# A change to a kernel

A Trainium2 kernel in raw Bass. Each change is traced through the code before it is run; then its result is given, and at the end why.

## The inputs

From the reference program:

~~~python
D_MODEL = 1024
BATCH = 1
SEQ = 256
DEPTH = 2
HEAD_DIM = 64
MOBA_HEADS = 8
MOBA_BLOCK = 256
MOBA_TOPK = 3
SB_HEADS = 8
MLA_HEADS = 8
MLA_Q_LORA = 256
MLA_KV_LORA = 128
MLA_NOPE = 64
MLA_ROPE = 32
MLA_V = 64
MLA_QK = MLA_NOPE + MLA_ROPE
ROPE_THETA = 500000.0
PARTIAL_ROT = HEAD_DIM // 4
Q_BLOCK = 128
D_FF = 2816
N_BRANCH = 3
BRANCH_W = 512
N_SUB = 3
EPS = 1e-6
MOBA_W = MOBA_HEADS * HEAD_DIM
SB_W = SB_HEADS * HEAD_DIM
SPLIT_1 = 3 * MOBA_W
SPLIT_2 = SPLIT_1 + 3 * SB_W
SPLIT_3 = SPLIT_2 + MLA_Q_LORA
SPLIT_4 = SPLIT_3 + MLA_KV_LORA
SPLIT_5 = SPLIT_4 + MLA_ROPE
N_IN = SPLIT_5 + N_BRANCH * D_MODEL
ROPE_THETA_2 = 10000.0
NORM_EPS = 1e-6
BIG = 1e9
NSA_HEADS = 8
NSA_KV_GROUPS = 2
NSA_HEADS_PER_GROUP = NSA_HEADS // NSA_KV_GROUPS
CMP_BLOCK = 32
CMP_STRIDE = 16
CMP_HIDDEN = 256
SLC_BLOCK = 64
SLC_TOPK = 16
WINDOW = 512
NSA_WIDTH = NSA_HEADS * HEAD_DIM
NSA_KV_WIDTH = NSA_KV_GROUPS * HEAD_DIM
DIFF_HEADS = 4
DIFF_QK_WIDTH = DIFF_HEADS * 2 * HEAD_DIM
def setup_inputs(seed=0):
    out = dict(first_inputs(seed))
    for name, value in second_inputs(seed + 1).items():
        if name != "x":
            out[name + "_2"] = value
    return out
def setup_inputs(seed=0):
    import zlib
    import numpy as np
    out = dict(_drawn_inputs(seed))
    spreads = {}
    factors = {'mla_q_norm': 4.281,
     'cmp_pos_k_2': 25.289,
     'cmp_k_w2_2': 2.675,
     'cmp_pos_v_2': 5.178,
     'diff_lq1_2': 4.712,
     'diff_lk1_2': 8.0,
     'diff_lq2_2': 3.483,
     'diff_lk2_2': 8.0,
     'diff_subln_2': 4.208,
     'sgu_norm_2': 8.0,
     'b_merge_2': 8.0,
     'sgu_b_2': 3.443,
     'ffn_norm_2': 2.92}
    for name, (base, spread) in spreads.items():
        noise = np.random.default_rng([zlib.crc32(name.encode()), seed]).standard_normal(out[name].shape)
        drawn = base * np.exp(spread * noise) if base else spread * noise
        out[name] = __import__('jax').numpy.asarray(drawn.astype(out[name].dtype))
    for name, factor in factors.items():
        out[name] = (out[name] * factor).astype(out[name].dtype)
    return out
~~~

## The kernel

This version passes the check below. Parts that the changes do not touch are left out, as marked.

~~~python
import math
from collections import Counter
from contextlib import ExitStack, contextmanager
import numpy as np
import concourse.bass as bass
from concourse import mybir
F32 = mybir.dt.float32
F32R = mybir.dt.float32r
I32 = mybir.dt.int32
ALU = mybir.AluOpType
ACT = mybir.ActivationFunctionType
AX = mybir.AxisListType
P = 128
S = 256
D = 1024
KD = D // P
DEPTH = 2
# ... lines 18 to 21 left out
TW = 2048
RING = 3
# ... lines 24 to 35 left out
ADA_PER_SUB = 24
ADA_UNITS = DEPTH * 3 * ADA_PER_SUB
# ... lines 38 to 66 left out
LAYER1 = {
# ... lines 68 to 95 left out
    "tile_used": 75, "ug_ready": 1, "vq_ready": 1, "vr_ready": 1, "vs_ready": 1, "vsum_ready": 1, "wt_ready":
# ... lines 97 to 107 left out
class Tally:
    def __init__(self, eng, sems):
        self.eng, self.sems, self.n, self.loops = eng, sems, Counter(), []
# ... lines 111 to 116 left out
    def counts(self, name):
        self.n[name] += 1
        return self.sems[name], UNIT.get(name, 1)
    def next(self, name, k=1):
        self.n[name] += k
        return self.sems[name], self.value(name, self.n[name])
    def nth(self, name, n):
        assert n >= 1, (name, n)
        return self.sems[name], self.value(name, n)
    @contextmanager
    def loop(self, count, per):
        before = Counter(self.n)
        with self.eng.Fori(0, count) as turn:
            self.loops.append((turn, per))
            yield turn
            self.loops.pop()
        for name in set(self.n) | set(per):
            made = self.n[name] - before[name]
            assert made in (0, per.get(name, 0)), (name, made)
            if made or not self.loops:
                self.n[name] = before[name] + per.get(name, 0) * count
def build(nc, w, ada, xin, cin, posin, const_in, block1_in, par1_in, block2_in, norms2_in, final_in, out):
    ctx = ExitStack()
    with ctx:
        def sb(name, shape, dt=F32):
            return ctx.enter_context(nc.sbuf_tensor(name, [P] + list(shape), dt))
        raw = sb("raw", [RING, TW])
        whi = sb("whi", [RING, TW], F32R)
# ... lines 145 to 152 left out
        ff = sb("ff", [4, S])
        adat = sb("adat", [2, D])
        cact = sb("cact", [D])
        merged = sb("merged", [KD, S])
        set_a = sb("set_a", [20, S])
        set_b = sb("set_b", [12, S])
        bufA = sb("bufA", [2, 384])
        bufB = sb("bufB", [2, 384])
# ... lines 161 to 163 left out
        tables2 = sb("tables2", [2, S])
        const = sb("const", [N_CONST])
        blk = sb("blk", [max(N_BLOCK1, N_BLOCK2)])
        par1_all = sb("par1_all", [DEPTH * N_PAR1])
        par1 = sb("par1", [N_PAR1])
        norms2_all = sb("norms2_all", [DEPTH * 16])
# ... lines 170 to 175 left out
        modc = sb("modc", [3, 24])
# ... lines 177 to 189 left out
        ps = ctx.enter_context(nc.psum_tensor("ps", [P, 8, 512], F32))
        def c(name, rows=P):
            a, b = CONSTS[name]
            return const[0:rows, a:b]
# ... lines 194 to 205 left out
        g_row = set_b[:, 4:8, :].rearrange("p c s -> p (c s)")
        h32 = merged
        H_BANK = (6, 7, 0, 1)
        final_row = adat[:, 0, :]
        ident = c("ident")
        stat = ps[:, 6, :].rearrange("p (c s) -> p c s", c=2)
        names = ["raw_full0", "raw_full1", "raw_full2", "hi_ready", "lo_ready", "tile_used",
                 "ada_full0", "ada_full1", "ada_used", "c_ready", "block1_over", "gt_ready", "first_used",
# ... lines 214 to 222 left out
                 "ct_ready", "ct_out", "rstd_ready", "vsum_ready", "ug_ready", "vr_ready", "oh_ready", "ol_ready",
                 "vs_ready", "sg_ready", "gh_pre", "gh_ready", "gl_ready", "lam_pre", "lam_exp",
                 "ang_ready", "tab_ready", "mix_done", "part_ready",
                 "xb32_ready", "hx_ready", "vq_ready", "odt_ready", "wt_ready"]
# ... lines 227 to 233 stand in the diff
        s_blk1 = ctx.enter_context(nc.semaphore("s_blk1"))
        s_blk2 = ctx.enter_context(nc.semaphore("s_blk2"))
        s_fnorm = ctx.enter_context(nc.semaphore("s_fnorm"))
        s_final = ctx.enter_context(nc.semaphore("s_final"))
        s_out = ctx.enter_context(nc.semaphore("s_out"))
        block = ctx.enter_context(nc.Block())
# ... lines 240 to 244 left out
        vb = set_b[:, 8:12, :].rearrange("p (t c) s -> p t (c s)", t=2)
        vm = set_a[:, 16:20, :].rearrange("p (t c) s -> p t (c s)", t=2)
        def q_sb(h, lo, hi):
            return set_b[64 * (h % 2):64 * (h % 2) + 64, h // 2, lo:hi]
        def k_sb(h, lo, hi):
            return set_b[64 * (h % 2):64 * (h % 2) + 64, 4 + h // 2, lo:hi]
# ... lines 251 to 254 left out
        pos_in = bufC[:, 0, 0:S].bitcast(I32)
        cq_raw = set_a[:, 12:15, :]
        kr = merged[64:96, 7, :]
        gs = ff[:, :, :]
        a32 = ff[:, 2:4, :]
        gate_sum = set_b[:, 0:2, :]
        up_sum = set_b[:, 2:4, :]
# ... lines 262 to 270 left out
        pcT = merged[0:N_CMP, :, :].rearrange("p a (b t) -> p (a b) t", b=2)
# ... lines 272 to 274 left out
        u_act = set_a[:, 0:4, :]
        vg = set_a[:, 4:8, :].rearrange("p (t c) s -> p t (c s)", t=2)
        hid = bufC[0:32, 0, 0:256]
# ... lines 278 to 288 stand in the diff
                self.turns, self.values, self.pair_units = turns, values, pair_units
                self.rows, self.double_turn, self.fused = rows, double_turn, fused
        def head_values(v, h, kb):
# ... lines 292 to 298 left out
                       lambda u: (64 * (u // 2 % 2), 64 * (u // 2 % 2) + 64), True)
        diff = Instance(q_sb, k_sb, 8, HD ** -0.5, 4, lambda u, kb: vb[:, kb, 128 * u:128 * u + 128], 1,
                        lambda u: (0, 128), False, fused=True)
# ... lines 302 to 314 stand in the diff
                    sp.wait_ge(sems["lo_ready"], turn * RING + j + 1)
                    sp.dma_start(raw[:, j, :], w[bass.ds(turn * RING + (RING + j), 1), :, :]
                                 .rearrange("a p n -> p (a n)")).then_inc(sems[f"raw_full{j}"], 16)
            for i in range(4):
                t, at = i // 2, slice(i % 2 * 512, i % 2 * 512 + 512)
                sp.wait_ge(s_final, i + 1)
                sp.dma_start(out[:, t, at], res[:, t, at]).then_inc(s_out, 16)
            sp.wait_ge(s_out, 64)
        @block.tensor
        def _(pe):
            T = Tally(pe, sems)
# ... lines 326 to 328 left out
            def blocks(out_ap, pairs, start=True, stop=True, skip=False):
                last = None
                for i, (sh, sl, mh, ml) in enumerate(pairs):
# ... lines 332 to 336 left out
            def tile():
                slot = T.n["lo_ready"] % RING
# ... lines 339 to 349 left out
            def features(bank, slot, width=256, nk=KD, chunks=2):
                if fresh_h[0]:
                    for k in range(KD):
                        pe.wait_ge(*T.next("h_ready"))
                        for i in range(chunks):
                            col = k * width + i * P
                            last = blocks(ps[:, bank, i * S:(i + 1) * S],
                                          [(whi[:, slot, col:col + P], wlo[:, slot, col:col + P],
# ... lines 358 to 361 left out
                for i in range(chunks):
                    last = blocks(ps[:, bank, i * S:(i + 1) * S],
                                  [(whi[:, slot, k * width + i * P:k * width + (i + 1) * P],
# ... lines 365 to 367 left out
            def tokens(bank, slot):
                for t in range(2):
                    last = blocks(ps[:, bank, t * S:(t + 1) * S],
                                  [(hhi[:, k, t * P:(t + 1) * P], hlo[:, k, t * P:(t + 1) * P],
                                    whi[:, slot, k * S:(k + 1) * S], wlo[:, slot, k * S:(k + 1) * S])
# ... lines 373 to 378 left out
                last.then_inc(*T.counts("tile_used"))
# ... lines 380 to 511 left out
                last.then_inc(*T.counts("tile_used"))
# ... lines 513 to 515 left out
            def output_projection(gate=None):
                def rows(slot, lower, c, t):
                    return blocks(ps[:, 2 * t + c, :],
                                  [(hhi[:, 4 * lower + k, t * P:(t + 1) * P], hlo[:, 4 * lower + k, t * P:(t + 1) * P],
                                    whi[:, slot, k * 512:(k + 1) * 512], wlo[:, slot, k * 512:(k + 1) * 512])
# ... lines 521 to 525 left out
                    rows(slot, 0, c_, 1).then_inc(*T.counts("tile_used"))
# ... lines 527 to 534 left out
                    rows(slot, 1, c_, 1).then_inc(*T.counts("tile_used"))
                turn_rows()
            def features_wide(bank, slot):
                order = [(i, k) for k in range(KD) for i in range(2)] if fresh_h[0] else \
                    [(i, k) for i in range(2) for k in range(KD)]
                for i, k in order:
# ... lines 541 to 543 left out
                    mm(ps[:, bank + i, :].rearrange("p (a s) -> p a s", a=2), whi[:, slot, col:col + P],
# ... lines 545 to 556 left out
                    features_wide(bank, slot).then_inc(*T.counts("tile_used"))
            def down(parity, first=False, end=False, gate=None):
# ... lines 559 to 562 left out
                for c_ in range(2):
                    for t in range(2):
                        last = blocks(ps[:, 2 * t + c_, :],
                                      [(yhi[:, parity, cc, t * P:(t + 1) * P], ylo[:, parity, cc, t * P:(t + 1) * P],
                                        whi[:, slot, cc * D + c_ * 512:cc * D + (c_ + 1) * 512],
                                        wlo[:, slot, cc * D + c_ * 512:cc * D + (c_ + 1) * 512]) for cc in range(2)],
# ... lines 569 to 571 left out
                last.then_inc(*T.counts("tile_used"))
            def ffn(gate=None):
# ... lines 574 to 576 left out
                with T.loop((NJ - 3) // 2, FFN_BODY):
                    for parity in (1, 0):
                        gate_up()
                        down(parity)
                gate_up()
                down(1)
# ... lines 583 to 595 stand in the diff
                        pe.wait_ge(*T.nth("pj_out", T.n["fills"] - 1))
                        rotate(c1("perm_moba"), set_a[:, 2 * i - 2:2 * i, :], ps[:, 6, :])
                project("tokens")
                pe.wait_ge(*T.nth("pj_out", T.n["fills"] - 1))
# ... lines 600 to 603 left out
                def beside_moba(s):
                    if s < 4:
                        project("features")
                    elif s < 6:
                        project("tokens")
                    elif s == 6:
                        project("features")
                    elif s == 7:
                        slot = tile()
                        features(open_fill(), slot, width=128, chunks=1).then_inc(*T.counts("tile_used"))
# ... lines 614 to 617 left out
                def beside_sticks(s):
                    if s == 0:
                        slot = tile()
                        bank = open_fill()
                        blocks(ps[0:96, bank, 0:S], [(whi[:, slot, k * 96:(k + 1) * 96],
                                                      wlo[:, slot, k * 96:(k + 1) * 96],
                                                      hhi[:, k, :], hlo[:, k, :]) for k in range(KD)])\
                            .then_inc(*T.counts("tile_used"))
# ... lines 626 to 632 left out
                    elif s in (1, 3, 6, 7):
# ... lines 634 to 636 left out
                    elif s == 2:
                        slot = tile()
                        wait_h(3)
                        for i in range(4):
                            bank = open_fill()
                            for j in range(2):
                                col = (2 * i + j) * MLA_QK
                                last = blocks(ps[0:96, bank, j * S:(j + 1) * S],
                                              [(whi[:, slot, k * 768 + col:k * 768 + col + MLA_QK],
# ... lines 646 to 648 left out
                            last.then_inc(*T.counts("tile_used" if i == 3 else "part_ready"))
                        pe.wait_ge(*T.nth("pj_out", T.n["fills"] - 4))
                        rotate(c1("perm_mla")[64:96, 64:128], kr, ps[64:128, 6, 0:S])
                    elif s == 4:
                        slot = tile()
                        for i in range(4):
                            bank = open_fill()
                            for j in range(2):
                                col = (2 * i + j) * P
                                last = blocks(ps[:, bank, j * S:(j + 1) * S],
                                              [(whi[:, slot, col:col + P], wlo[:, slot, col:col + P],
# ... lines 660 to 670 left out
                            last.then_inc(*T.counts("tile_used" if t == 1 else "part_ready"))
# ... lines 672 to 697 left out
            with T.loop(DEPTH, LAYER2) as layer:
                pe.wait_ge(s_blk2, layer * 16 + 16)
# ... lines 700 to 711 left out
                    tokens(open_fill(), slot).then_inc(*T.counts("tile_used"))
# ... lines 713 to 715 left out
                features(open_fill(), slot, width=128, chunks=1).then_inc(*T.counts("tile_used"))
# ... lines 717 to 734 left out
                        last.then_inc(*T.counts("tile_used"))
# ... lines 736 to 838 left out
        def _(act):
            T = Tally(act, sems)
            A = nc.scalar.activation
            def split_high():
                k = T.n["hi_ready"]
                slot = k % RING
                act.wait_ge(*T.next(f"raw_full{slot}"))
                if k - (RING - 1) >= 1:
                    act.wait_ge(*T.nth("tile_used", k - (RING - 1)))
                A(whi[:, slot, :], raw[:, slot, :], ACT.Copy).then_inc(*T.counts("hi_ready"))
            def split_ahead():
                if T.n["hi_ready"] < T.n["tile_used"] + RING:
# ... lines 851 to 854 left out
                    act.wait_ge(*T.next("tile_used"))
                else:
                    T.n["tile_used"] += 1
# ... lines 858 to 860 left out
            def take(dst, scale=1.0, rows=P):
                A(dst, taken(rows).rearrange("p (a s) -> p a s", a=2) if len(dst.shape) == 3 else taken(rows),
                  ACT.Copy, scale=scale).then_inc(*T.counts("pj_out"))
# ... lines 864 to 901 left out
            def unit_rows(order):
                for t, c_ in order:
                    x_square(t, c_)
                    if (t, c_) == (0, 1):
                        row_root(x_sums, 0, 2, r_x, T.counts("x_rms"))
                row_root(x_sums, 1, 3, r_x, T.counts("x_rms"), "xsq_ready")
                act.drain()
                A(unit_x[:, 1, side(0)], x[:, 1, side(0)], ACT.Copy, scale=r_x[:, 1:2]).then_inc(*T.counts("u1_ready"))
# ... lines 910 to 937 left out
            def pair_taken(dst, n_units):
                T.n["o_ready"] += n_units
                act.wait_ge(*T.nth("o_ready", T.n["o_ready"]))
                A(dst, ps[:, 3, 0:S], ACT.Copy).then_inc(*T.counts("yhi_ready"))
# ... lines 942 to 949 left out
            def turned(ins, u, o0):
# ... lines 951 to 954 left out
                A(bufC[:, u % 2, :], ps[:, bank, 0:384], ACT.Copy).then_inc(*T.counts("pt_ready"))
# ... lines 956 to 970 left out
            def sticks(n, beside):
                r0, o0 = T.n["r_ready"], T.n["o_ready"]
                for s in range(HEADS + 3):
                    split_ahead()
                    if 2 <= s <= HEADS + 1:
# ... lines 976 to 979 left out
                        A(bufC[:, u % 2, :], bufA[:, u % 2, :], ACT.Exp).then_inc(*T.counts("w_ready"))
# ... lines 981 to 1014 left out
            def merged_part(half):
                act.wait_ge(*T.nth("m_free", T.n["gates"] // 2 - 1 + half))
                A(hhi[:, 4 * half:4 * half + 4, :], merged[:, 4 * half:4 * half + 4, :], ACT.Copy, scale=0.5)\
# ... lines 1018 to 1030 left out
            def last_tile_done(more):
                if more is None:
                    split_ahead()
                else:
                    with act.If(more):
                        split_ahead()
            def ffn(plain, more=None):
                def gate_up():
# ... lines 1039 to 1041 left out
                    A(gate_sum, ps[:, 4:6, S:2 * S], ACT.Copy).then_inc(*T.counts("gb_ready"))
# ... lines 1043 to 1045 left out
                    act.wait_ge(*T.next("tile_used"))
                    A(up_sum, ps[:, 6:8, S:2 * S], ACT.Copy).then_inc(*T.counts("ub_ready"))
# ... lines 1048 to 1050 left out
                with T.loop((NJ - 3) // 2, FFN_BODY):
                    for _ in range(2):
                        gate_up()
                        tile_done(False)
                gate_up()
                use_ln_exp()
                last_tile_done(more)
# ... lines 1058 to 1078 stand in the diff
                    tile_done()
                    take(set_a[:, 2 * i:2 * i + 2, :])
                for i in range(2):
                    tile_done()
                    take(va[:, :, i * S:(i + 1) * S])
                def beside_moba(s):
# ... lines 1085 to 1087 left out
                    if s < 4:
                        take(set_b[:, 2 * s:2 * s + 2, :], scale=HD ** -0.5 if s < 2 else 1.0)
                    elif s < 6:
                        take(vb[:, :, (s - 4) * S:(s - 3) * S])
                    elif s == 6:
                        take(cq_raw[:, 0:2, :])
                    else:
                        A(cq_raw[:, 2, :], taken()[:, 0:S], ACT.Copy).then_inc(*T.counts("pj_out"))
                attend(moba, 0, beside_moba)
                def beside_sticks(s):
                    if s == 0:
# ... lines 1099 to 1102 left out
                        A(kr, ps[64:96, 4 + T.n["pj_out"] % 2, 0:S], ACT.Copy).then_inc(*T.counts("pj_out"))
                        for i in range(3):
                            act.wait_ge(*T.next("t2_ready"))
                            A(smallhi[:, i * S:(i + 1) * S], set_a[:, 4 + i, :], ACT.Copy)\
                                .then_inc(*T.counts("hh_ready"))
                    elif s in (1, 3, 5, 6, 7, 8):
                        merge_step({1: 0, 3: 1, 5: 2, 6: 0, 7: 1, 8: 2}[s], 0, s // 6, True)
                    elif s == 2:
# ... lines 1111 to 1116 left out
                    elif s == 4:
# ... lines 1118 to 1136 left out
            with T.loop(DEPTH, LAYER2) as layer:
                sublayer_begin(norms2[:, 0:8])
                act.wait_ge(s_blk2, layer * 16 + 16)
# ... lines 1140 to 1164 left out
                def aux(dst, src):
                    act.wait_ge(*T.next("aux_ready"))
                    A(dst, src, ACT.Copy).then_inc(*T.counts("aux_out"))
# ... lines 1168 to 1171 left out
                for kind in range(2):
                    act.wait_ge(*T.next("xb32_ready"))
                    A(smallhi[:, 0:480], xb32, ACT.Copy).then_inc(*T.counts("hx_ready"))
# ... lines 1175 to 1188 left out
                A(merged[0:N_CMP, :, :].rearrange("p a b -> p (a b)"), ps[0:N_CMP, 0:4, :].rearrange("p a b -> p (a b)"),
                  ACT.Copy).then_inc(*T.counts("ct_out"))
# ... lines 1191 to 1231 left out
                for half in range(2):
                    for k in range(3):
                        merge_step(k, 1, half)
                    if half == 0:
                        act.wait_ge(*T.next("gh_pre"))
                        A(yhi[:, 0, :, :], set_b[:, 0:4, :], ACT.Copy).then_inc(*T.counts("gh_ready"))
# ... lines 1238 to 1241 left out
                ffn(True, layer < DEPTH - 1)
        @block.vector
        def _(v):
            T = Tally(v, sems)
            tt, ts, stt = nc.vector.tensor_tensor, nc.vector.tensor_scalar, nc.vector.scalar_tensor_tensor
# ... lines 1247 to 1253 left out
            def split_low():
                slot = T.n["lo_ready"] % RING
                v.wait_ge(*T.next("hi_ready"))
                tt(wlo[:, slot, :], raw[:, slot, :], whi[:, slot, :].bitcast(F32), ALU.subtract)\
                    .then_inc(*T.counts("lo_ready"))
            def tile_done(wait=True):
                if T.n["lo_ready"] < T.n["tile_used"] + RING:
                    split_low()
                if wait:
                    v.wait_ge(*T.next("tile_used"))
                else:
                    T.n["tile_used"] += 1
            def ada_unit(out_ap):
                slot = T.n["ada_used"] % 2
                v.wait_ge(*T.next(f"ada_full{slot}"))
                nc.vector.tensor_tensor_reduce(adat[:, slot, :], adat[:, slot, :], cact[:, :], 1.0, 0.0,
                                               ALU.mult, ALU.add, out_ap).then_inc(*T.counts("ada_used"))
            def shift_scale(s):
                v.drain()
                tt(modf[:, s, 0:16], modc[:, s, 0:16], p1("ada_b", 24 * s, 16), ALU.add)
                v.drain()
                stt(out=modf[:, s, 8:16], in0=modf[:, s, 8:16], scalar=1.0, in1=p1("norm_pre", 8 * s, 8),
                    op0=ALU.add, op1=ALU.mult)
                v.drain()
            def gate_of(s, weight):
                v.drain()
                tt(modf[:, s, 16:24], modc[:, s, 16:24], p1("ada_b", 24 * s + 16, 8), ALU.add)
                v.drain()
                stt(out=modf[:, s, 16:24], in0=modf[:, s, 16:24], scalar=1.0, in1=p1("norm_post", 8 * s, 8),
                    op0=ALU.add, op1=ALU.mult)
                if weight != 1.0:
                    v.drain()
                    ts(modf[:, s, 16:24], modf[:, s, 16:24], weight, None, ALU.mult)
# ... lines 1287 to 1294 left out
            def add_result(t, ready):
                v.drain()
                v.wait_ge(*T.next(ready))
                for c_ in range(2):
                    last = stt(out=x[:, t, side(c_)], in0=res[:, t, side(c_)], scalar=r_res[:, t:t + 1],
                               in1=x[:, t, side(c_)], op0=ALU.mult, op1=ALU.add)
                    if (t, c_) != (1, 1):
                        last.then_inc(*T.counts("x_ready"))
            def add_plain(t, c_, done):
                v.wait_ge(*T.next(done))
# ... lines 1305 to 1315 stand in the diff
                    ts(unit_x[:, t, side(c_)], x[:, t, side(c_)], r_x[:, t:t + 1], None, ALU.mult)\
                        .then_inc(*T.counts("u_ready"))
            def take_gate():
                v.wait_ge(*T.next("grow_out"))
                nc.vector.tensor_copy(g_row, ps[:, 4:6, :].rearrange("p b s -> p (b s)"))
            def sublayer_end(plain, dones):
                if plain:
                    for i, (t, c_) in enumerate(((0, 0), (1, 0), (0, 1), (1, 1))):
                        add_plain(t, c_, dones[i])
                else:
                    for name in dones:
                        T.n[name] += 1
                    v.drain()
                    gated(0, 0)
                    gated(1, 0)
                    gated(0, 1)
# ... lines 1332 to 1337 stand in the diff
                    v.wait_ge(*T.next("t2_ready"))
                    nc.vector.tensor_copy(hhi[:, m, :], h32[:, m, :])
                    v.drain()
                    tt(hlo[:, m, :], h32[:, m, :], hhi[:, m, :].bitcast(F32), ALU.subtract)\
                        .then_inc(*T.counts("h_ready"))
                split_low()
# ... lines 1344 to 1347 left out
            def rope(dst, src, rot, cos, sin, scratch):
# ... lines 1349 to 1352 left out
                tt(dst, dst, scratch, ALU.add).then_inc(*T.counts("rope_done"))
                v.drain()
            rot6 = ps[:, 6, :].rearrange("p (c s) -> p c s", c=2)
            def masks(ins, u, e0):
# ... lines 1357 to 1361 left out
                for i, (a, b, m) in enumerate(((0, 128, c("negmask")[:, 128:256]), (128, 384, c("negmask")))):
                    last = nc.vector.tensor_tensor_reduce(bufA[:, u % 2, a:b], ps[:, bank, a:b], m, -ins.scale, 3e38,
                                                          ALU.add, ALU.min, nmax[:, u % 2, i:i + 1])
                last.then_inc(*T.counts("sm_ready"))
            def norms(ins, u, factor):
# ... lines 1367 to 1373 left out
                elif ins.fused and u % 2:
                    ts(r, r, lam[:, 4:5], None, ALU.mult)
                    v.drain()
                for i, (a, b) in enumerate(((0, 128), (128, 384))):
                    if ins.fused and u % 2:
                        last = stt(out=bufB[:, 0, a:b], in0=bufB[:, 1, a:b], scalar=r[:, i:i + 1],
                                   in1=bufB[:, 0, a:b], op0=ALU.mult, op1=ALU.add)
                    else:
                        last = ts(bufB[:, u % 2, a:b], bufB[:, u % 2, a:b], r[:, i:i + 1], None, ALU.mult)
                if not ins.fused or u % 2:
                    last.then_inc(*T.counts("p_ready"))
            def pair_low(n, pair):
                v.wait_ge(*T.next("yhi_ready"))
                tt(ylo[:, n % 2, pair, :], ps[:, 3, 0:S],
                   yhi[:, n % 2, pair, :].bitcast(F32), ALU.subtract).then_inc(*T.counts("y_ready"))
# ... lines 1389 to 1404 left out
            def sticks(n, beside):
                w0 = T.n["w_ready"]
                for s in range(HEADS + 3):
# ... lines 1408 to 1419 left out
                    if 1 <= s <= HEADS:
                        u = s - 1
                        v.wait_ge(*T.next("l_ready"))
                        stt(out=bufB[:, u % 2, :], in0=bufA[:, u % 2, :], scalar=0.0, in1=bufB[:, u % 2, :],
                            op0=ALU.max, op1=ALU.add).then_inc(*T.counts("sp_ready"))
# ... lines 1425 to 1429 left out
            def merge_step(k, n, half, later=False):
# ... lines 1431 to 1443 left out
                else:
                    stt(out=gs[:, :, :], in0=gs[:, :, :], scalar=1.0, in1=branch, op0=ALU.add, op1=ALU.mult)
                    v.drain()
                    tt(m, m, gs[:, :, :], ALU.add).then_inc(*T.counts("m_free"))
# ... lines 1448 to 1474 left out
            def last_tile_done(more):
                if more is None:
                    split_low()
                else:
                    apart()
                    with v.If(more):
                        split_low()
            def ffn(ada_units=0, ada_if=None, after=lambda: None, more=None, plain=False):
                chunk = [0]
                modulations = modc[:, :, :].rearrange("p a b -> p (a b)")
# ... lines 1485 to 1487 left out
                def ada(step, turn=None, count=ada_units):
# ... lines 1489 to 1501 left out
                    else:
                        apart()
                        with v.If(ada_if):
                            units()
                def gate_up():
# ... lines 1507 to 1509 left out
                    tt(gate_sum, gate_sum, ps[:, 4:6, 0:S], ALU.add).then_inc(*T.counts("ga_ready"))
# ... lines 1511 to 1513 left out
                    tt(up_sum, up_sum, ps[:, 6:8, 0:S], ALU.add).then_inc(*T.counts("ua_ready"))
# ... lines 1515 to 1522 left out
                    tt(ylo[:, parity, 0:2, :], a32, yhi[:, parity, 0:2, :].bitcast(F32), ALU.subtract)\
# ... lines 1524 to 1526 left out
                ada(0)
                gate_up()
                tile_done(False)
                ada(1)
                extra = {3: ADA_BESIDE_1, 2: ADA_BESIDE_2, 0: {}}[ada_units]
                with T.loop((NJ - 3) // 2, {**FFN_BODY, **extra}) as turn:
                    for i in range(2):
                        gate_up()
                        tile_done(False)
                        ada(2 + i, turn)
                after()
                gate_up()
                last_tile_done(more)
                T.n["tile_used"] += 1
                ada(10, count=2)
                if not plain:
# ... lines 1543 to 1586 stand in the diff
            with T.loop(DEPTH, LAYER1) as layer:
                nc.vector.tensor_copy(par1[:, :], par1_all[:, bass.ds(layer * N_PAR1, N_PAR1)])
                shift_scale(0)
                new_gain()
                ts(gate_b[:, 0:24], p1("b_gate"), 0.5, None, ALU.mult)
# ... lines 1592 to 1597 stand in the diff
                        rope(set_a[:, 2 * i - 2:2 * i, :], set_a[:, 2 * i - 2:2 * i, :], rot6, over(cos1, 2),
                             over(sin1, 2), rstd[:, :, :])
                tile_done(False)
                rope(set_a[:, 6:8, :], set_a[:, 6:8, :], rot6, over(cos1, 2), over(sin1, 2), rstd[:, :, :])
# ... lines 1602 to 1612 left out
                def beside_sticks(s):
                    if s == 0:
# ... lines 1615 to 1618 left out
                        for i in range(3):
                            g = p1("q_norm", i, 1) if i < 2 else p1("kv_norm")
                            stt(out=set_a[:, 4 + i, :], in0=cq_raw[:, i, :], scalar=g, in1=rstd[:, i // 2, :],
                                op0=ALU.mult, op1=ALU.mult).then_inc(*T.counts("t2_ready"))
                        v.drain()
                        for i in range(3):
                            v.wait_ge(*T.next("hh_ready"))
                            tt(smalllo[:, i * S:(i + 1) * S], set_a[:, 4 + i, :],
                               smallhi[:, i * S:(i + 1) * S].bitcast(F32), ALU.subtract)\
                                .then_inc(*T.counts("h_ready"))
                    elif s in (1, 3, 5, 6, 7, 8):
# ... lines 1630 to 1632 left out
                    elif s == 2:
# ... lines 1634 to 1638 left out
                    elif s == 4:
# ... lines 1640 to 1654 left out
                ffn(ada_units=2, ada_if=layer < DEPTH - 1, after=lambda: (gate_of(2, 0.5), new_gate()))
            v.nop().then_inc(*T.counts("block1_over"))
            v.wait_ge(*T.next("tab_ready"))
            cos2, sin2 = tables2[:, 0, :], tables2[:, 1, :]
            with T.loop(DEPTH, LAYER2) as layer:
                nc.vector.tensor_copy(norms2[:, :], norms2_all[:, bass.ds(layer * 16, 16)])
                nc.vector.tensor_copy(lam[:, 6:8], c("lam_init")[:, bass.ds(layer * 2, 2)])
# ... lines 1662 to 1664 left out
                v.wait_ge(s_blk2, layer * 16 + 16)
# ... lines 1666 to 1717 left out
                tt(l15, l15, over(cml[:, 0, :], N_CMP, 2), ALU.subtract).then_inc(*T.counts("cs_ready"))
# ... lines 1719 to 1734 left out
                def beside_nsa(s):
                    if s in (3, 5, 7, 9):
                        q_ = set_b[:, s - 3:s - 1, :]
# ... lines 1738 to 1743 left out
                def beside_diff(s):
# ... lines 1745 to 1747 left out
                    elif s < 10:
# ... lines 1749 to 1751 left out
                tt(rsum[:, 0, :], esum[:, :, 0], esum[:, :, 1], ALU.add).then_inc(*T.counts("vsum_ready"))
                T.n["sq_ready"] += 2
                split_low()
# ... lines 1755 to 1760 left out
                for t in range(2):
                    last = ts(vg[:, t, :], vg[:, t, :], rsum[:, 0, t:t + 1], None, ALU.mult)
                last.then_inc(*T.counts("vs_ready"))
                for i in range(4):
                    v.wait_ge(*T.next("oh_ready"))
                    last = stt(out=ylo[:, 1, i, :], in0=odt[:, i, :], scalar=lam[:, 5:6],
                               in1=yhi[:, 1, i, :].bitcast(F32), op0=ALU.mult, op1=ALU.subtract)
# ... lines 1768 to 1770 left out
                for g in range(4):
                    stt(out=set_b[:, g, :].rearrange("p (n t) -> p n t", n=2),
                        in0=sg[:, g, :].rearrange("p (n t) -> p n t", n=2), scalar=c2("sgu_norm")[:, g:g + 1],
                        in1=over(c2("sgu_b")[:, g * P:(g + 1) * P], 2), op0=ALU.mult, op1=ALU.add)
                v.drain()
                v.wait_ge(*T.next("ug_ready"))
                tt(set_b[:, 0:4, :], set_b[:, 0:4, :], u_act, ALU.mult).then_inc(*T.counts("gh_pre"))
                v.drain()
                for half in range(2):
                    for k in range(3):
                        merge_step(k, 1, half)
                    if half == 0:
                        v.wait_ge(*T.next("gh_ready"))
                        tt(ylo[:, 0, :, :], set_b[:, 0:4, :], yhi[:, 0, :, :].bitcast(F32), ALU.subtract)\
# ... lines 1785 to 1789 left out
                ffn(more=layer < DEPTH - 1, plain=True)
            v.drain()
            v.wait_ge(s_fnorm, 16)
            v.wait_ge(*T.nth("u1_ready", T.n["u_ready"] // 3))
            for t in range(2):
                for c_ in range(2):
# ... lines 1796 to 1809 stand in the diff
                    g.dma_start(adat[:, i, :], ada[bass.ds(turn * 2 + (18 + i), 1), :, :]
                                .rearrange("a p n -> p (a n)")).then_inc(sems[f"ada_full{i}"], 16)
            g.wait_ge(sems["ada_used"], ADA_UNITS - 16)
            g.dma_start(final_row, final_in.partition_broadcast(P)).then_inc(s_fnorm, 16)
            g.wait_ge(sems["block1_over"], 1)
            for l in range(DEPTH):
                if l:
                    g.wait_ge(sems["mix_done"], l)
# ... lines 1818 to 1820 left out
                g.affine_select(out=wt, in_=wt, compare_op=ALU.is_ge, fill=0.0, base=0, pattern=[[0, 4], [1, P]],
                                channel_multiplier=-1).then_inc(sems["wt_ready"], 1)
PI2 = (6.28125, 2029.0 / 2 ** 20, 2 * math.pi - 6.28125 - 2029.0 / 2 ** 20)
ROUND = 1.5 * 2.0 ** 23
def constants():
# ... lines 1826 to 1832 left out
    put(c, CONSTS, "inv1024", 1.0 / D)
# ... lines 1834 to 1843 left out
    put(c, CONSTS, "invf", inv[i % half][:, None])
    put(c, CONSTS, "rsign", np.where(i % HD < half, -1.0, 1.0)[:, None])
    put(c, CONSTS, "lam_init", np.array([v for l in range(DEPTH)
                                         for v in (0.8 - 0.6 * math.exp(-0.3 * l), 1 - (0.8 - 0.6 * math.exp(-0.3 * l)))]))
# ... lines 1848 to 1855 left out
    def rotation(n_rot, size, start):
        h = n_rot // 2
        fr = np.power(f(500000.0), -np.arange(0, n_rot, 2, dtype=f) / f(n_rot)).astype(f)
        ang = (np.arange(S, dtype=f)[:, None] * fr[None, :]).astype(f)
        cos, sin = np.cos(ang).astype(f).T, np.sin(ang).astype(f).T
# ... lines 1861 to 1953 left out
def kernel(**inputs):
# ... lines 1955 to 1958 left out
    ada = inp["ada_w"].reshape(DEPTH, D, 3 * ADA_PER_SUB, P).transpose(0, 2, 3, 1).reshape(ADA_UNITS, P, D)
# ... lines 1960 to 1991 left out
~~~

## The check

Each version is built for the chip and then run in the instruction-level simulator with its race detector on. The run must end, and the outputs must be finite and agree with the reference within bounds. A version can fail by a data race, a semaphore race, a deadlock, NaN or inf, wrong values, a read of memory that it has not written, or a refusal by the build. The simulator fills memory that was never written with NaN and refuses most reads of bytes that still belong to an earlier tile. The race detector takes semaphore waits and drains, with what follows from them, as order. Queue order serves between TensorE's matmuls and transposes, except in the row-tile case below; on another engine it does not order a compute instruction's write after an earlier compute instruction's read, whatever the distance. It also counts as data races, when nothing orders them, two engines on one PSUM bank and 32-partition quadrant, reads included; two matmuls from different row tiles of one tiling mode into one bank and quadrant; and two Pool instructions in which different Q7 cores both read or both write the same 16 partitions, the cores being counted from each operand's start partition. A wait on an engine's compute instruction covers its earlier compute instructions. Most reads of SBUF or PSUM bytes last written under another tensor's name are refused, padding included.

## Change 1, to the kernel above

~~~diff
--- before.py
+++ after.py
@@ -227,7 +227,7 @@
         sems = {n: ctx.enter_context(nc.semaphore(n)) for n in names}
         s_load = ctx.enter_context(nc.semaphore("s_load"))
         s_x = ctx.enter_context(nc.semaphore("s_x"))
-        s_first = [ctx.enter_context(nc.semaphore(f"s_first{i}")) for i in range(4)]
+        s_first = [ctx.enter_context(nc.semaphore(f"s_first{i}")) for i in range(16)]
         s_c = ctx.enter_context(nc.semaphore("s_c"))
         s_const = ctx.enter_context(nc.semaphore("s_const"))
         s_pos = ctx.enter_context(nc.semaphore("s_pos"))
@@ -278,11 +278,12 @@
         gT = bufC[0:32, 1, 0:256]
         xb32 = bufA[:, :, :].rearrange("p a b -> p (a b)")[:, 0:480]
         cmpl = bufB[:, 0, 0:240]
-        first_ada = [raw[:, i // 2, (i % 2) * D:(i % 2 + 1) * D] for i in range(6)]
+        first_ada = [raw[:, 1 + i // 2, (i % 2) * D:(i % 2 + 1) * D] for i in range(4)]
         first_ada += [t.rearrange("p a s -> p (a s)") for t in
-                      (set_b[:, 0:4, :], set_b[:, 4:8, :], set_b[:, 8:12, :], set_a[:, 8:12, :], set_a[:, 12:16, :],
-                       set_a[:, 16:20, :], merged[:, 0:4, :], merged[:, 4:8, :], ff[:, :, :])]
-        first_ada += [adat[:, 1, :]]
+                      (set_b[:, 0:4, :], set_b[:, 4:8, :], set_b[:, 8:12, :], set_a[:, 16:20, :],
+                       merged[:, 0:4, :], merged[:, 4:8, :], ff[:, :, :])]
+        first_ada += [adat[:, 0, :], adat[:, 1, :]]
+        first_ada += [first_ada[2], first_ada[3], first_ada[4]]
         class Instance:
             def __init__(self, q, k, units, scale, turns, values, pair_units, rows, double_turn, fused=False):
                 self.q, self.k, self.units, self.scale = q, k, units, scale
@@ -302,13 +303,16 @@
         @block.sync
         def _(sp):
             sp.dma_start(cact[:, :], cin.partition_broadcast(P)).then_inc(s_c, 16)
-            for i in range(0, 4):
-                sp.dma_start(first_ada[i], ada[i]).then_inc(s_first[i // 4], 16)
-            sp.dma_start(x[:, :, :], xin).then_inc(s_x, 16)
-            for i in range(8, 12):
-                sp.dma_start(first_ada[i], ada[i]).then_inc(s_first[i // 4], 16)
-            for j in range(RING):
-                sp.wait_ge(sems["first_used"], 2 * j + 2)
+            for i in (0, 3):
+                sp.dma_start(first_ada[i], ada[i]).then_inc(s_first[i], 16)
+            sp.dma_start(raw[:, 0, :], w[0]).then_inc(sems["raw_full0"], 16)
+            for i in (6, 9, 12):
+                sp.dma_start(first_ada[i], ada[i]).then_inc(s_first[i], 16)
+            for i in (13, 14, 15):
+                sp.wait_ge(sems["first_used"], i - 10)
+                sp.dma_start(first_ada[i], ada[i]).then_inc(s_first[i], 16)
+            for j, used in ((1, 2), (2, 15)):
+                sp.wait_ge(sems["first_used"], used)
                 sp.dma_start(raw[:, j, :], w[j]).then_inc(sems[f"raw_full{j}"], 16)
             with sp.Fori(0, N_TILES // RING - 1) as turn:
                 for j in range(RING):
@@ -583,13 +587,13 @@
                 down(0, end=True, gate=gate)
                 turn_rows()
             pe.wait_ge(s_const, 16)
-            pe.wait_ge(s_blk1, 32)
             turn_rows()
             with T.loop(DEPTH, LAYER1):
                 fresh_h[0] = True
                 ffn(0)
                 fresh_h[0] = True
                 free6[0] = None
+                pe.wait_ge(s_blk1, 32)
                 for i in range(4):
                     project("features")
                     if i:
@@ -1058,21 +1062,23 @@
                 T.n["tile_used"] += 1
                 last_tile_done(more)
                 sublayer_end(plain, ("bank_done", "bank_done", "bank_done", "tile_used"))
-            act.dma_start(pos_in, posin.partition_broadcast(P)).then_inc(s_pos, 16)
             act.dma_start(const[:, :], const_in).then_inc(s_const, 16)
-            for i in (*range(4, 8), *range(12, 16)):
-                act.dma_start(first_ada[i], ada[i]).then_inc(s_first[i // 4], 16)
+            for i in (1, 2, 4, 5, 7, 8, 10, 11):
+                act.dma_start(first_ada[i], ada[i]).then_inc(s_first[i], 16)
             act.wait_ge(s_const, 16)
             act.wait_ge(s_c, 16)
             A(cact[:, :], cact[:, :], ACT.Silu).then_inc(*T.counts("c_ready"))
-            act.wait_ge(*T.next("ang_ready"))
-            A(tables2[:, :, :], tables2[:, :, :], ACT.Sin).then_inc(*T.counts("tab_ready"))
             use_ln_exp()
             unit_rows(((0, 0), (1, 0), (0, 1)))
             split_high()
-            split_high()
-            with T.loop(DEPTH, LAYER1):
+            act.wait_ge(*T.next("ang_ready"))
+            A(tables2[:, :, :], tables2[:, :, :], ACT.Sin).then_inc(*T.counts("tab_ready"))
+            T.n["hi_ready"] += 1
+            with T.loop(DEPTH, LAYER1) as layer:
                 sublayer_begin(modf[:, 0, 8:16], modf[:, 0, 0:8])
+                with act.If(layer < 1):
+                    act.wait_ge(sems["raw_full1"], 16)
+                    A(whi[:, 1, :], raw[:, 1, :], ACT.Copy).then_inc(sems["hi_ready"], 1)
                 ffn(False)
                 sublayer_begin(modf[:, 1, 8:16], modf[:, 1, 0:8])
                 for i in range(4):
@@ -1305,11 +1311,12 @@
                 last = tt(x[:, t, side(c_)], x[:, t, side(c_)], ps[:, 2 * t + c_, :], ALU.add)
                 if (t, c_) != (1, 1):
                     last.then_inc(*T.counts("x_ready"))
-            def unit_rows():
+            def square_last():
                 v.drain()
                 last = x[:, 1, side(1)]
                 nc.vector.tensor_tensor_reduce(res[:, 1, side(1)], last, last, 1.0, 0.0, ALU.mult, ALU.add,
                                                x_sums[:, 1, 1:2]).then_inc(*T.counts("xsq_ready"))
+            def unit_rows():
                 for t, c_ in ((0, 0), (0, 1), (1, 1)):
                     if (t, c_) != (0, 1):
                         v.wait_ge(*T.next("x_rms"))
@@ -1332,6 +1339,7 @@
                     add_result(0, "ga_rms")
                     gated(1, 1)
                     add_result(1, "gb_rms")
+                square_last()
                 unit_rows()
             def sublayer_begin():
                 for m in range(KD):
@@ -1543,44 +1551,20 @@
                     take_gate()
                 sublayer_end(plain, ("bank_done", "bank_done", "bank_done", "tile_used"))
             v.wait_ge(s_const, 16)
-            v.wait_ge(s_pos, 16)
-            posf, ang, kf = bufA[:, 0, 0:S], bufA[:, 1, 0:S], bufB[:, 0, 0:S]
-            nc.vector.tensor_copy(posf, pos_in[:, :])
-            v.drain()
-            ts(ang, posf, c("invf"), None, ALU.mult)
-            v.drain()
-            for i, quarter in enumerate((0.25, 0.0)):
-                ts(kf, ang, 1.0 / (2 * math.pi), quarter, ALU.mult, ALU.add)
-                v.drain()
-                ts(kf, kf, ROUND, ROUND, ALU.add, ALU.subtract)
-                v.drain()
-                r = tables2[:, i, :]
-                stt(out=r, in0=kf, scalar=-PI2[0], in1=ang, op0=ALU.mult, op1=ALU.add)
-                v.drain()
-                stt(out=r, in0=kf, scalar=-PI2[1], in1=r, op0=ALU.mult, op1=ALU.add)
-                v.drain()
-                stt(out=r, in0=kf, scalar=-PI2[2], in1=r, op0=ALU.mult, op1=ALU.add)
-                v.drain()
-                if i == 0:
-                    ts(r, r, math.pi / 2, None, ALU.add)
-                else:
-                    ts(r, r, c("rsign"), None, ALU.mult)
-                v.drain()
-                last = ts(r, r, -3.1415925, 3.1415925, ALU.max, ALU.min)
-            last.then_inc(*T.counts("ang_ready"))
             v.wait_ge(*T.next("c_ready"))
             for i in range(16):
-                if i % 4 == 0:
-                    v.wait_ge(s_first[i // 4], 64)
-                if i == 4:
+                v.wait_ge(s_first[i], 16)
+                nc.vector.tensor_tensor_reduce(first_ada[i], first_ada[i], cact[:, :], 1.0, 0.0, ALU.mult, ALU.add,
+                                               modc[:, 0, i:i + 1]).then_inc(*T.counts("first_used"))
+                if i == 3:
                     v.wait_ge(s_x, 16)
                     for j in range(3):
                         v.nop().then_inc(*T.counts("x_ready"))
-                nc.vector.tensor_tensor_reduce(first_ada[i], first_ada[i], cact[:, :], 1.0, 0.0, ALU.mult, ALU.add,
-                                               modc[:, 0, i:i + 1]).then_inc(*T.counts("first_used"))
-            unit_rows()
-            split_low()
-            v.wait_ge(s_blk1, 32)
+                    square_last()
+                elif i == 9:
+                    split_low()
+                elif i == 11:
+                    unit_rows()
             v.wait_ge(s_load, 16 * N_LOADS)
             cos1, sin1 = tables[:, 0, :], tables[:, 1, :]
             cosm, sinm = tables[64:96, 2, :], tables[64:96, 3, :]
@@ -1592,6 +1576,7 @@
                 sublayer_begin()
                 ffn(ada_units=3, after=lambda: (gate_of(0, 0.5), new_gate(), shift_scale(1), new_gain()))
                 sublayer_begin()
+                v.wait_ge(s_blk1, 32)
                 for i in range(4):
                     tile_done(False)
                     if i:
@@ -1796,14 +1781,48 @@
                     tt(res[:, t, side(c_)], unit_x[:, t, side(c_)], final_row[:, side(c_)], ALU.mult).then_inc(s_final, 1)
         @block.gpsimd
         def _(g):
+            g.dma_start(x[:, :, :], xin).then_inc(s_x, 16)
+            g.dma_start(pos_in, posin.partition_broadcast(P)).then_inc(s_pos, 16)
             g.dma_start(par1_all[:, :], par1_in).then_inc(s_load, 16)
             g.dma_start(norms2_all[:, :], norms2_in[:, 0:16 * DEPTH]).then_inc(s_load, 16)
+            g.wait_ge(s_const, 16)
+            g.wait_ge(s_pos, 16)
+            posf, ang, kf, part_ = bufA[:, 0, 0:S], bufA[:, 1, 0:S], bufB[:, 0, 0:S], bufB[:, 1, 0:S]
+            g.tensor_copy(posf, pos_in[:, :])
+            g.drain()
+            g.tensor_scalar(ang, posf, c("invf"), None, ALU.mult)
+            g.drain()
+            for i, quarter in enumerate((0.25, 0.0)):
+                g.tensor_scalar(kf, ang, 1.0 / (2 * math.pi), quarter, ALU.mult, ALU.add)
+                g.drain()
+                g.tensor_scalar(kf, kf, ROUND, ROUND, ALU.add, ALU.subtract)
+                g.drain()
+                r = tables2[:, i, :]
+                g.tensor_scalar(part_, kf, -PI2[0], None, ALU.mult)
+                g.drain()
+                g.tensor_tensor(r, ang, part_, ALU.add)
+                g.drain()
+                g.tensor_scalar(part_, kf, -PI2[1], None, ALU.mult)
+                g.drain()
+                g.tensor_tensor(r, r, part_, ALU.add)
+                g.drain()
+                g.tensor_scalar(part_, kf, -PI2[2], None, ALU.mult)
+                g.drain()
+                g.tensor_tensor(r, r, part_, ALU.add)
+                g.drain()
+                if i == 0:
+                    g.tensor_scalar(r, r, math.pi / 2, None, ALU.add)
+                else:
+                    g.tensor_scalar(r, r, c("rsign"), None, ALU.mult)
+                g.drain()
+                last = g.tensor_scalar(r, r, -3.1415925, 3.1415925, ALU.max, ALU.min)
+            last.then_inc(sems["ang_ready"], 1)
+            g.wait_ge(sems["first_used"], 16)
+            for i in range(2):
+                g.dma_start(adat[:, i, :], ada[16 + i]).then_inc(sems[f"ada_full{i}"], 16)
             g.dma_start(tables[:, :, :], block1_in[:, N_BLOCK1:N_BLOCK1 + 4 * S]
                         .rearrange("p (a s) -> p a s", a=4)).then_inc(s_blk1, 16)
             g.dma_start(blk[:, 0:N_BLOCK1], block1_in[:, 0:N_BLOCK1]).then_inc(s_blk1, 16)
-            g.wait_ge(sems["first_used"], 16)
-            for i in range(2):
-                g.dma_start(adat[:, i, :], ada[16 + i]).then_inc(sems[f"ada_full{i}"], 16)
             with g.Fori(0, (ADA_UNITS - 16) // 2 - 1) as turn:
                 for i in range(2):
                     g.wait_ge(sems["ada_used"], turn * 2 + i + 1)
~~~

### Trace

1. Hunks in order.
   - `s_first` grows from 4 to 16 semaphores.
   - `first_ada` is rebuilt: raw slots 1 and 2 (four halves), three set_b parts, `set_a[:, 16:20]`, two merged halves, ff, adat 0 and 1, then entries 2, 3, 4 again.
   - SP issues units 0, 3, w[0], 6, 9, 12, then 13 to 15 behind `first_used`, then w[1] and w[2].
   - PE moves the `s_blk1` wait into the loop.
   - ACT drops the pos DMA and issues eight units. It delays the Sin, calls `split_high()` once, adds 1 to `T.n["hi_ready"]`, and splits slot 1 by hand inside `act.If(layer < 1)`.
   - DVE separates `square_last` from `unit_rows`, calls it in `sublayer_end`, loses the angle code, reorders its prologue, and moves the `s_blk1` wait.
   - Pool takes over the x and pos loads, the angles, and the order of the adat and table loads.

2. Are there 16 units, and does each land once? The list has 4+7+2+3 = 16 entries. SP issues 0, 3, 6, 9, 12, 13, 14, 15; ACT issues 1, 2, 4, 5, 7, 8, 10, 11. Each increments its own `s_first[i]` by 16, and DVE waits `s_first[i], 16`. No two DMAs share a count.

3. Are the reused buffers free? Unit 13 overwrites entry 2 after `first_used` 3, so units 0..2 are done. Unit 14 overwrites entry 3 after 4, and unit 15 overwrites entry 4 after 5. w[1] fills raw slot 1 after 2, when units 0 and 1 are done. w[2] fills slot 2 after 15, which covers units 13 and 14, the later users of slot 2. w[0] goes to slot 0, which no unit uses now. Pool reloads adat 0 and 1 after `first_used` 16. These writes are ordered.

4. Could the prologue deadlock? DVE at i == 3 needs `s_x`, from Pool's first DMA. It then gives three `x_ready` and `xsq_ready`, and ACT's `unit_rows` reads those. At i == 9 DVE's `split_low()` needs `hi_ready` 1, which ACT gives after its `unit_rows` and `raw_full0`; SP issued w[0] before any wait on `first_used`. At i == 11 DVE waits for `x_rms`, already under way on ACT. ACT then waits for `ang_ready`, which needs only `s_const` and `s_pos`. No cycle shows.

5. Is the Pool code legal and ordered? It touches only SBUF, never PSUM. The fused multiply-add is written as two instructions, with a drain between dependent ones. The first op of the second pass overwrites kf, whose last reader was drained; the undrained final op touches `tables2[:, 0, :]` only. All operands start at partition 0, so each Q7 core keeps to its own partitions. ACT's Sin waits on `ang_ready`, whose increment sits on the last op and covers the earlier ones. tables2 is thus written before it is read.

6. Does the moved `s_blk1` wait uncover a read? DVE binds `cos1, sin1` before the loop but first uses them in the rope after the new wait; PE's `c1("perm_moba")` comes after its wait too. The printed first FFN uses par1, covered by `s_load`. Uses in left-out lines are not seen.

7. What does the hand-written split of slot 1 leave in ACT's counts? The old prologue called `split_high()` twice. Each call runs `act.wait_ge(*T.next(f"raw_full{slot}"))`, so it left hi_ready = 2, raw_full0 = 1, raw_full1 = 1. The new one calls it once and adds `T.n["hi_ready"] += 1`, leaving hi_ready = 2, raw_full0 = 1, raw_full1 = 0. The manual code is `act.wait_ge(sems["raw_full1"], 16)`, which bypasses the tally. No printed line adds one to `T.n["raw_full1"]`.

8. Do increments and slots otherwise fit? The literal `.then_inc(sems["hi_ready"], 1)` happens only in turn 0 and stands for tile 1. DVE's second `split_low`, at the end of its `sublayer_begin`, waits for `hi_ready` 2 and is met, since ACT's own `sublayer_begin` precedes the If. The 105 tiles a layer are 35 per slot, so the loop assertion compares 35 with 35 and cannot see the missing start count. The build accepts it.

9. Follow the ring in layer 0.
   - Tile 2: k = 2, slot 2, waits `raw_full2` count 1, 16. Right.
   - Tile 3: k = 3, slot 0, raw_full0 goes 1 to 2, 32. Right.
   - Tile 4: k = 4, slot 1, raw_full1 goes 0 to 1, giving 16 where the passing code gave 32.

   The semaphore has been at 16 since w[1], so this wait holds nothing. Tile 37: slot 1, its 13th load, 13·16 = 208 needed, 192 waited. Last of layer 0: ACT's 105 splits run from tile 2 to tile 106, the last being k = 106, slot 1, the 36th load, 576 needed, 560 waited. In layer 1 the base moves by 35 and the lag of one load stays.

10. Does another edge order tile 4's DMA before ACT's read? SP waits `lo_ready` ≥ 2 and issues the DMA into `raw[:, 1, :]`, which signals only `raw_full1`. ACT's other wait is `tile_used` ≥ 4 − 2 = 2, PE's report that tile 1 was used; PE and DVE know of tile 1's low part, not of tile 4's load. SP signals nothing else ACT waits on. DVE's `split_low` of tile 4 waits `hi_ready`, which ACT gives after the same weak wait. So the read for `A(whi[:, slot, :], raw[:, slot, :], ...)` and the DMA write have no order. The Trainium skill's DMA page says only the full completion count means the data has landed; here that is 32.

11. Could it count as a semaphore race? Value 16 on `raw_full1` comes only from w[1], because w[4] is issued after `lo_ready` 2, which follows w[1]'s landing. The value has one source, so the fault is in the data.

12. Weighing: the prologue ordering, Pool code and ada buffers hold as printed. The uncounted `raw_full1` load leaves ACT's read of raw slot 1 unordered with its DMA on every schedule, from tile 4 in the first layer's FFN. Stale weights could follow if it ran on, but the race detector should meet the unordered pair first. A data race is forecast.

Verdict before the run: it fails with a data race (chance of passing: 4 in 100).

### Result

The version failed with a data race.

~~~text
RaceCondition: Single-core race (core 0)
READ(raw) without proper synchronization with prior op WRITE(raw) that updates raw_full1 to 32, but this READ only waited on raw_full1 >= 16. The prior op is SDMA packets on HWDGE queue of SP (qSPDynamicHW) engines 0,1,2,3,4,5,6,7,8,9,10,11,12,13,14,15 (#13 on engine 0).
Prior Instruction I-95 :  SP DMACopy out=[dt.float32@raw_set+2048:[[6144, 128], [1, 2048]], R64[SP_bcreg0_lo:SP_bcreg0_hi]] in=[dt.float32@in_w_set:R[SP_tmp_93][[2048, 128], [1, 2048]], R64[SP_bcreg0_lo:SP_bcreg0_hi]] queue=qSPDynamicHW mode=Copy oob_is_err=True cce_op=AluOpType.bypass single_packet=False ant_dge_precooked=True  update:S[raw_full1]+=16
Current Instruction I-7135 : ACT Activation wait:S[tile_used]>=R[Activation_tmp_7129] out=[dt.float32r@whi_set+2048:[[6144, 128], [1, 2048]]] in=[dt.float32@raw_set+2048:[[6144, 128], [1, 2048]], 0, 1, 0] func=ActivationFunctionType.Copy  update:S[hi_ready]++1
~~~

## Trying a fix

Steps 7, 9 and 10 found it: the message's `raw_full1 >= 16` is tile 4's ACT wait, and its 32 is the SP reload's count. The repair must add the uncounted first load to `T.n["raw_full1"]` before the loop, beside the `hi_ready` addition.

~~~diff
--- before.py
+++ after.py
@@ -1075,4 +1075,5 @@
             A(tables2[:, :, :], tables2[:, :, :], ACT.Sin).then_inc(*T.counts("tab_ready"))
             T.n["hi_ready"] += 1
+            T.n["raw_full1"] += 1
             with T.loop(DEPTH, LAYER1) as layer:
                 sublayer_begin(modf[:, 0, 8:16], modf[:, 0, 0:8])
~~~

With the tally starting at 1, tile 4 waits for 32, tile 37 for 208 and tile 76 for 416, as in the passing code. The added line lies outside the loop, so its assertion still compares 35 with 35, and the hand-written wait for 16 in turn 0 still names the first load. The remaining risk is a second fault past tile 4: the moved `s_blk1` wait or the reused buffers against left-out lines. A pass is likely. Chance of passing: 88 in 100.

The patched version passed the check.

The pass bears out the cause and shows no second fault behind it in the simulator; the patched version was not run on a chip. The patch cures the fault: ACT's slot-1 splits wait again for their own load, with no more order than the kernel had. It gives up no part of the change. The change's hunks passed together, so none is proven alone.

## Why change 1 failed

The rule is in the message and in the Trainium skill's DMA page: data has landed only at the full completion count, here that of the load being read. Before the change the second `split_high()` took its wait from the tally, so the next load of that slot got the next count. A chip would be exposed too: ACT could split stale or half-landed weights (not run).

The trace in hindsight. The forecast was right, by the right cause. Steps 7, 9 and 10 decided it, and their finding holds. In step 10 the sentence "SP signals nothing else ACT waits on" is false as written: SP's DMAs also raise `s_c`, `raw_full0` and `raw_full2`, and ACT waits on them. The counts of these that ACT has waited for before tile 4's split cover the `cact` load and tiles 0, 2 and 3, not tile 4's load, so the step's conclusion stands. The pass with one added line leaves nothing of the doubts in steps 2 to 6 about the ada buffers, the prologue, the Pool angles and the `s_blk1` wait, as far as the simulator checks them. Step 6 left uses in omitted lines open, and the 35 loads per slot in steps 8 and 9 rest on 105 `tile_used` in `LAYER1` and partly unprinted bodies; the finding needs neither.

To carry over. When a call that advances a wait tally is replaced by a hand-written wait and an adjusted counter, check that every counter the call advanced is carried over, the load semaphore's as well as the output's, by computing the next wait on the same slot.
